# A change to a kernel

A Trainium2 kernel in raw Bass. Each change is traced through the code before it is run; then its result is given, and at the end why.

## The inputs

From the reference program:

~~~python
D_MODEL = 1024
BATCH = 1
SEQ = 256
DEPTH = 2
EPS = 1e-6
GLA_HEADS = 4
GLA_DK = 128
GLA_DV = 256
GLA_GATE_RANK = 16
GLA_GATE_TAU = 16.0
GLA_CHUNK = 64
GLA_PROJ = GLA_HEADS * (2 * GLA_DK + 2 * GLA_DV) + GLA_GATE_RANK
SWA_HEADS = 16
SWA_KV_HEADS = 4
SWA_GROUP = SWA_HEADS // SWA_KV_HEADS
SWA_HEAD_DIM = 64
SWA_WINDOW = 128
SWA_BLOCK = 128
ROT_DIM = SWA_HEAD_DIM // 4
ROPE_THETA = 500000.0
PEER_HEADS = 8
PEER_N_KEYS = 128
PEER_EXPERTS = PEER_N_KEYS * PEER_N_KEYS
PEER_TOPK = 16
PEER_QDIM = 256
PEER_BLOCK = 128
CHUNK = 64
Q_BLOCK = 128
D_FF = 4 * D_MODEL
A_HEADS = 4
A_DQK = 128
A_DV = D_MODEL // A_HEADS
B_HEADS = 8
B_NOPE = 128
B_ROPE = 64
B_VDIM = D_MODEL // B_HEADS
B_QLORA = 384
B_KVLORA = 256
ROPE_THETA_2 = 10000.0
N_A = DEPTH // 2
N_B = DEPTH - N_A
A_PROJ = A_HEADS * (2 * A_DQK + A_DV) + D_MODEL + 2 * A_HEADS
_drawn_inputs = setup_inputs
def setup_inputs(seed=0):
    out = dict(first_inputs(seed))
    for name, value in second_inputs(seed + 1).items():
        if name != "x":
            out[name + "_2"] = value
    return out
def setup_inputs(seed=0):
    import zlib
    import numpy as np
    out = dict(_drawn_inputs(seed))
    spreads = {}
    factors = {'norm_g': 3.314,
     'gla_b_g2': 4.359,
     'gla_norm_g': 7.062,
     'kv_mod_b': 6.407,
     'kv_norm_g': 8.0,
     'swa_sinks': 8.0,
     'mod_b_2': 2.682,
     'norm_g_2': 3.094,
     'a_head_norm_2': 8.0,
     'b_q_norm_2': 8.0,
     'kv_mod_b_2': 8.0,
     'kv_norm_2': 8.0,
     'kv_lora_norm_2': 8.0}
    for name, (base, spread) in spreads.items():
        noise = np.random.default_rng([zlib.crc32(name.encode()), seed]).standard_normal(out[name].shape)
        drawn = base * np.exp(spread * noise) if base else spread * noise
        out[name] = __import__('jax').numpy.asarray(drawn.astype(out[name].dtype))
    for name, factor in factors.items():
        out[name] = (out[name] * factor).astype(out[name].dtype)
    return out
~~~

## The kernel

This version passes the check below. Parts that the changes do not touch are left out, as marked.

~~~python
from contextlib import ExitStack
import numpy as np
import concourse.bass as bass
from concourse import mybir
from concourse.alu_op_type import AluOpType as ALU
ACT = mybir.ActivationFunctionType
AX = mybir.AxisListType.X
F32 = mybir.dt.float32
I32 = mybir.dt.int32
U32 = mybir.dt.uint32
F32R = mybir.dt.float32r
BF16 = mybir.dt.bfloat16
P = 128
D = 1024
DC = D // P
SEQ = 256
# ... lines 17 to 20 left out
BANK = 512
NEG = -1.0e30
H_GLA, DV = 4, 256
GATE_TAU = 16.0
CHUNK = 64
SWA_H, SWA_KV, SWA_D = 16, 4, 64
PEER_H, KEYS, TOPK = 8, 128, 16
N_EXP = KEYS * KEYS
HK = PEER_H * TOPK
LORA_Q, LORA_KV, NOPE, ROPE, MLA_H = 384, 256, 128, 64, 8
FF = 4096
# ... lines 32 to 51 left out
TILE0 = {}
# ... lines 53 to 55 left out
        TILE0[_name] = _at
# ... lines 57 to 91 left out
def build(nc, io, marks):
    new_marks = {}
    with ExitStack() as ctx:
        def sb(name, shape, dt=F32):
            return ctx.enter_context(nc.sbuf_tensor(name, shape, dt))
        def sem(name):
# ... lines 98 to 105 stand in the diff
        cols = sb("cols", [P, N_COLS])
        rows = sb("rows", [P, N_ROWS_KEPT])
        subk = sb("subk", [P, 2, 2, KEYS])
        w_gates = sb("w_gates", [P, DC, 8])
        modc = sb("modc", [P, STRIPS, 8])
        c_act = sb("c_act", [P, 16])
        scale_c = sb("scale_c", [P, 8])
        scale_c2 = sb("scale_c2", [P, 8])
        ident = sb("ident", [P, P])
        ones = sb("ones", [P, P])
        zeros = sb("zeros", [P, P])
        iota = sb("iota", [P, P])
        band = sb("band", [P, 2 * P])
        after = sb("after", [P, 2 * P])
        blockm = sb("blockm", [P, 2 * P])
        upper = sb("upper", [P, P])
        trig = sb("trig", [P, 2, NT, ROT1 + ROT2])
        stat = sb("stat", [P, 64])
        ps = ctx.enter_context(nc.psum_tensor("ps", [P, 8, BANK], F32))
        pos_i = sb("pos_i", [P, 4], I32)
        q_i = sb("q_i", [P, NT * 40], I32)
        split_hi = sb("split_hi", [P, 2, D], F32R)
        split_lo = sb("split_lo", [P, 2, D], F32R)
        with ExitStack() as scope:
# ... lines 130 to 137 stand in the diff
        gate_lo = sb("gate_lo", [P, 2, SEQ], F32R)
        class Area:
            def __init__(self, buf, at=0):
                self.buf, self.at = buf, at
            def take(self, *shape):
                n = int(np.prod(shape))
                ap = self.buf[:, self.at:self.at + n]
                self.at += n
# ... lines 146 to 159 left out
        LAYER = common.at
        kept = gate[:, LAYER:LAYER + NT * D].rearrange("p (a b) -> p a b", a=NT)
        vector_steps, scalar_steps, tensor_steps, gpsimd_steps = (
            sem("vector_steps"), sem("scalar_steps"), sem("tensor_steps"), sem("gpsimd_steps"))
        slab_landed = [[sem(f"slab_landed{j}_{e}") for e in range(2)] for j in range(RING)]
        slab_used = sem("slab_used")
        hi_made, lo_made = sem("hi_made"), sem("lo_made")
        gate_lo_made = sem("gate_lo_made")
        hi_free, lo_free = sem("hi_free"), sem("lo_free")
        banks_free = sem("routes_banks_free")
        x_kept, x_back = sem("x_kept"), sem("x_back")
        sems = {"V": vector_steps, "A": scalar_steps, "T": tensor_steps, "G": gpsimd_steps, "S": slab_used, "L": lo_free}
        inputs_landed = sem("inputs_landed")
        gla_in_landed = sem("gla_inputs_landed")
        head_norm_landed = sem("head_norm_landed")
        first_mod_landed = [[sem(f"first_mod_landed_{q}{k}") for k in range(DC)] for q in ("scalar", "gpsimd")]
        first_mod_used = sem("first_mod_used")
        mod_landed = [sem("mod_landed0"), sem("mod_landed1")]
        mod_used = sem("mod_used")
# ... lines 179 to 188 stand in the diff
            def __init__(self, eng, key):
                self.eng, self.key, self.n, self.seen = eng, key, 0, {}
            def step(self, mark=None):
                self.n += 1
                if mark:
                    new_marks[mark] = (self.key, self.n)
                return 1
            def wait_ge(self, semaphore, value):
                if self.seen.get(id(semaphore), 0) < value:
                    self.seen[id(semaphore)] = value
                    self.eng.wait_ge(semaphore, value)
        def when(mark):
            key, value = marks.get(mark, ("V", 1))
            return sems[key], value
        def slab_done(s, mark=None):
# ... lines 204 to 259 left out
        def strip_sum_tensor(acc, bank, at=0):
# ... lines 261 to 272 left out
        def strip_loads_gpsimd(pool, l):
# ... lines 274 to 276 left out
            pool.wait_ge(u_drained, (l + 1) * 68)
# ... lines 278 to 368 left out
        free = {b: [] for b in range(8)}
        def junk(n, size):
            return xn.rearrange("p a b -> p (a b)")[:, n * size:(n + 1) * size]
        def stats_scalar(a, name, after, src=None, n=D, parts=NT):
# ... lines 373 to 387 left out
        def std_scalar(a, name, parts=NT):
# ... lines 389 to 405 left out
        def turn_tensor(t, name, src, ready, bank=0, chunks=DC):
# ... lines 407 to 419 left out
        def turned_vector(v, name, dst, mul=None, add=None, bank=0, chunks=DC, out=None):
            for c in range(chunks):
                v.wait_ge(*when(f"{name}.turned{c // 2}"))
                src = ps[:, bank + c // 2, (c % 2) * SEQ:(c % 2 + 1) * SEQ]
# ... lines 424 to 436 left out
        def gemm_T(t, name, weights, blocks, chunks, src, ready, bank=0, nbanks=4):
            per = min(blocks, 4 if chunks == 3 else SLAB // (chunks * P))
            for b in range(blocks):
                s = START[weights] + b // per
                w = slab(t, s) if b % per == 0 else ring[:, s % RING, :]
                bk = bank + (b // 2) % nbanks
# ... lines 443 to 445 left out
                for c in range(chunks):
                    for mark in ready(c):
                        t.wait_ge(*when(mark))
                    at = (b % per) * chunks * P + c * P
# ... lines 450 to 457 left out
        def gemm_M(t, name, weights, chunks, per, width, src, ready, bank=0):
# ... lines 459 to 463 left out
            for c in range(chunks):
# ... lines 465 to 468 left out
                for nb in range(nbs):
                    n = min(BANK, width - nb * BANK)
                    at = (c % per) * width + nb * BANK
# ... lines 472 to 482 left out
        def residual_vector(v, name, ready, bank=0, scale=None, returned=0):
# ... lines 484 to 582 left out
        def gla_tensor(t):
# ... lines 584 to 611 left out
            for n in range(NCH - 1):
                i, lo = n // 2, (n % 2) * CHUNK
                bk = 4 + 2 * (n % 2)
# ... lines 615 to 627 left out
            for i in range(NT):
                t.wait_ge(*when(f"gla.masked{i}"))
                t.wait_ge(*when("gla.q_own"))
                for g in range(2):
                    bk = (0 if i == 0 else 2) + g
# ... lines 633 to 659 left out
        def gla_scalar(a):
            for g in range(4):
                a.wait_ge(*when(f"gla_qk.full{g}"))
                dst = (q if g < 2 else k)[:, 2 * (g % 2):2 * (g % 2) + 2, :].rearrange("p a b -> p (a b)")
# ... lines 664 to 692 left out
            for i in range(NT):
                for g in range(2):
                    bk = 2 * i + g
# ... lines 696 to 703 left out
        def gla_vector(v):
# ... lines 705 to 727 left out
            nc.vector.tensor_tensor(restart.rearrange("p (n c) -> p n c", c=CHUNK),
                                    b4[:, :, CHUNK - 1:CHUNK].to_broadcast([P, H_GLA * NCH, CHUNK]), b4,
                                    ALU.subtract).then_inc(vector_steps, v.step("gla.bdec"))
# ... lines 731 to 757 left out
            for n in range(NCH - 1):
                bk = 4 + 2 * (n % 2)
                v.wait_ge(*when(f"gla.kv{n}"))
                for h in range(H_GLA):
                    src = ps[:, bk + h // 2, (h % 2) * DV:(h % 2 + 1) * DV]
                    if n == 0:
                        ins = nc.vector.tensor_copy(state[:, 0, h, :], src)
                    else:
                        at = (n + 1) * CHUNK - 1
# ... lines 767 to 793 left out
        peer_qT = gate[:, LAYER:LAYER + 2 * PEER_H * SEQ].rearrange("p (g n) -> p g n", g=2 * PEER_H)
# ... lines 795 to 806 left out
        assert A.at <= 4224
# ... lines 808 to 815 left out
        PAIR = 2
        selT = take_bf16(2 + W_PARTS, SEQ * PAIR).rearrange("p n (t q) -> p n t q", q=PAIR)
        keys_bf = take_bf16(1, KEYS)[:, 0, :]
        hot_c = [take_bf16(GROUP, KEYS) for _ in range(2)]
# ... lines 820 to 851 stand in the diff
                    if g % 4 == 0:
                        for mark in free[bk]:
                            t.wait_ge(*when(mark))
                        t.wait_ge(*when(f"pq{l}.out{min(7, 2 * (g // 4) + 1)}"))
                    ins = nc.tensor.matmul(ps[:, bk, (g % 4) * KEYS:(g % 4 + 1) * KEYS], peer_qT[:, g, i * P:(i + 1) * P],
                                           subk[:, l, g % 2, :], start=True, stop=True)
                    if g % 4 == 3:
                        ins.then_inc(tensor_steps, t.step(f"sc{l}.full{i}{g // 4}"))
                        free[bk] = [f"sc{l}.out{i}{g // 4}"]
# ... lines 861 to 863 left out
            first_tile = TILE0[f"u{l}"]
            def u_slab(i, j):
                t.eng.wait_ge(u_drained, i * 8 + (l * 68 + j + 1))
                for e in range(2):
                    tile = first_tile + 2 * j + e
                    out = ps[:, j % 4, e * SEQ:(e + 1) * SEQ]
                    t.eng.wait_ge(hi_made, i * 16 + (tile + 1))
                    for part in (hT_hi, hT_lo):
                        for c in range(DC):
                            nc.tensor.matmul(out, split_hi[:, e, c * P:(c + 1) * P], part[:, c, :],
                                             start=(part is hT_hi and c == 0), stop=False)
                    t.eng.wait_ge(lo_made, i * 16 + (tile + 1))
                    for c in range(DC):
                        ins = nc.tensor.matmul(out, split_lo[:, e, c * P:(c + 1) * P], hT_hi[:, c, :],
                                               start=False, stop=(c == DC - 1))
                        if c == 0:
                            ins.then_inc(hi_free, 1)
                    ins.then_inc(lo_free, 1)
            with t.eng.Fori(0, 3) as i:
                for j in range(8):
                    u_slab(i, j)
            for j in range(6):
                u_slab(3, j)
            peer_turn_tensor(t, l)
            for j in range(6, 8):
                u_slab(3, j)
# ... lines 890 to 896 stand in the diff
        def strip_sum(t, chunks_used):
            t.eng.wait_ge(mod_used, chunks_used)
            strip_sum_tensor(mod_acc, 7).then_inc(strip_summed, 1)
        def split_hi_scalar(a, name, i, j, e, per=4):
            tile = TILE0[name] + 2 * j + e
            s = START[name] + j
            slot = s % RING
            if name in ("v0", "v1"):
                a.eng.wait_ge(lo_free, i * (2 * per) + (tile + 1))
                nc.scalar.activation(gate_hi[:, e, :], at(gate, i, 2 * per * SEQ, (2 * j + e) * SEQ, SEQ), ACT.Copy)
            a.eng.wait_ge(slab_landed[slot][e], i * (8 * per) + 16 * (s // RING + 1))
            a.eng.wait_ge(hi_free, i * (2 * per) + (tile + 1))
            nc.scalar.activation(split_hi[:, e, :], ring[:, slot, e * D:(e + 1) * D], ACT.Copy).then_inc(hi_made, 1)
        def split_lo_gpsimd(g, name, i0, i1):
            g.eng.wait_ge(lo_made, i0 * 8 + TILE0[name])
            with g.eng.Fori(i0, i1) as i:
                for j in range(4):
                    slot = (START[name] + j) % RING
                    for e in range(2):
                        tile = TILE0[name] + 2 * j + e
                        g.eng.wait_ge(hi_made, i * 8 + (tile + 1))
                        g.eng.wait_ge(lo_free, i * 8 + (tile + 1))
                        nc.gpsimd.tensor_tensor(split_lo[:, e, :], ring[:, slot, e * D:(e + 1) * D],
                                                split_hi[:, e, :].bitcast(F32), ALU.subtract).then_inc(lo_made, 1)
            g.seen.clear()
        def split_lo_vector(v, name, i, j, e):
            tile = TILE0[name] + 2 * j + e
            v.eng.wait_ge(hi_made, i * 16 + (tile + 1))
            v.eng.wait_ge(lo_free, i * 16 + (tile + 1))
            if name in ("v0", "v1"):
                nc.vector.tensor_tensor(gate_lo[:, e, :], at(gate, i, 16 * SEQ, (2 * j + e) * SEQ, SEQ),
                                        gate_hi[:, e, :].bitcast(F32), ALU.subtract).then_inc(gate_lo_made, 1)
            nc.vector.tensor_tensor(split_lo[:, e, :], ring[:, (START[name] + j) % RING, e * D:(e + 1) * D],
                                    split_hi[:, e, :].bitcast(F32), ALU.subtract).then_inc(lo_made, 1)
        def peer_score_scalar(a, l):
            for e in range(2):
                split_hi_scalar(a, f"peer_q{l}", 0, 0, e)
            a.wait_ge(x_kept, 16 * (l + 1))
            for c in range(DC):
                a.wait_ge(*when(f"n2_{l}.T{c}"))
                nc.scalar.activation(hT_hi[:, c, :], hT[:, c, :], ACT.Copy) \
                    .then_inc(scalar_steps, a.step(f"pq{l}.hi{c}"))
            for g in range(8):
# ... lines 940 to 948 stand in the diff
                    nc.scalar.activation(scores[:, i, 4 * g:4 * g + 4, :].rearrange("p a b -> p (a b)"),
                                         ps[:, 4 + g, :], ACT.Copy).then_inc(scalar_steps, a.step(f"sc{l}.out{i}{g}"))
            for j in range(4):
                nc.scalar.activation(stat[:, 60 + j:61 + j], zeros[:, 0:1], ACT.Copy).then_inc(u_drained, 1)
            def drain(i, j):
# ... lines 954 to 959 stand in the diff
                        split_hi_scalar(a, f"u{l}", i, j, e, 8)
                    if j:
                        drain(i, j - 1)
                    elif not first:
                        drain(i - 1, 7)
                    if j == 4 and isinstance(i, int) and i == 3:
                        a.wait_ge(*when(f"chosen{l}"))
                        w = e_sel[:, 2, :, :].rearrange("p a b -> p (a b)")
                        nc.scalar.activation(w, w, ACT.Exp).then_inc(scalar_steps, a.step(f"weights{l}.exp"))
            step(0, True)
            with a.eng.Fori(1, 3) as i:
# ... lines 971 to 979 stand in the diff
            v.wait_ge(vector_steps, v.n)
            nc.vector.max_index(idx[:, 0:8], vals[:, 0:8], src).then_inc(vector_steps, v.step())
            nc.vector.match_replace(left, vals[:, 0:8], src, -3.0e38).then_inc(vector_steps, v.step())
            v.wait_ge(vector_steps, v.n)
            nc.vector.max(vals[:, 8:16], left).then_inc(vector_steps, v.step())
            v.wait_ge(vector_steps, v.n)
            nc.vector.max_index(idx[:, 8:16], vals[:, 8:16], left).then_inc(vector_steps, v.step())
        def peer_choose_vector(v, l):
            for c in range(DC):
# ... lines 989 to 994 stand in the diff
                for g in range(2 * PEER_H):
                    top16(v, scores[:, i, g, :], s_left, top_v[:, g, :], top_i[:, g, :])
                v.wait_ge(vector_steps, v.n)
                nc.vector.tensor_copy(top_if, top_i).then_inc(vector_steps, v.step())
                for h in range(PEER_H):
                    v.wait_ge(vector_steps, v.n)
                    nc.vector.tensor_tensor(
                        cand.rearrange("p (a b) -> p a b", a=TOPK),
                        top_v[:, 2 * h, :].unsqueeze(2).to_broadcast([P, TOPK, TOPK]),
                        top_v[:, 2 * h + 1, :].unsqueeze(1).to_broadcast([P, TOPK, TOPK]), ALU.add) \
# ... lines 1005 to 1008 left out
                for part, (op, n) in enumerate(((ALU.logical_shift_right, 4), (ALU.bitwise_and, 15))):
# ... lines 1010 to 1013 left out
                    for hh in range(2):
# ... lines 1015 to 1026 left out
                        nc.vector.tensor_reduce(e_sel[:, part, i, cut], match.rearrange("p a b c -> p (a b) c"),
                                                AX, ALU.add).then_inc(vector_steps, v.step())
# ... lines 1029 to 1035 left out
            v.wait_ge(*when(f"weights{l}.exp"))
            nc.vector.tensor_reduce(big, w, AX, ALU.add).then_inc(vector_steps, v.step())
# ... lines 1038 to 1040 left out
            nc.vector.tensor_tensor(w, w, stat[:, 16:32].unsqueeze(2).to_broadcast([P, NT * PEER_H, TOPK]), ALU.mult) \
                .then_inc(vector_steps, v.step(f"weights{l}"))
# ... lines 1043 to 1062 left out
        def peer_turn_tensor(t, l):
            t.wait_ge(*when(f"weights{l}"))
# ... lines 1065 to 1071 left out
        def at(ap2d, i, step, off, n):
            if isinstance(i, int):
                return ap2d[:, i * step + off:i * step + off + n]
            return ap2d[:, bass.ds(i * step + off, n)]
# ... lines 1076 to 1099 left out
        def routes_merge_vector(v, p, i, j):
            v.eng.wait_ge(routes_full, i * 8 + (p * GROUPS + j + 1))
            gv = gate[:, :].rearrange("p (n t) -> p n t", t=SEQ)[:, (p % 2) * HALF:(p % 2 + 1) * HALF, :]
            if isinstance(i, int):
                dst = gv[:, :, 64 * i + 8 * j:64 * i + 8 * j + 8]
            else:
                dst = gv[:, :, bass.ds(i * 64 + 8 * j, 8)]
            nc.vector.tensor_tensor(dst, dst, ps[:, 5 + j % 2, :].rearrange("p (t n) -> p n t", t=8),
                                    ALU.mult).then_inc(banks_free, 1)
        STRIP_CHUNKS = [[0], [1], [2], [3, 4], [5], [6], [7], []]
        def routed_slab_vector(v, name, l, i, j, first, with_strip=False):
            odd = name[0] == "v"
            p = 2 * l + odd
            routes_group_vector(v, p, i, j, first)
            if first and j == 0 and not odd:
                v.eng.wait_ge(lo_made, TILE0[name] + TILES // 2)
            for e in range(2):
# ... lines 1117 to 1128 stand in the diff
            if j == 7:
                strip_store_vector(v, l, i - 2)
        def peer_routes_vector(v, l):
            for name in (f"u{l}", f"v{l}"):
                for j in range(8):
                    routed_slab_vector(v, name, l, 0, j, True)
                for i0, i1 in ((1, 2), (2, 4)):
# ... lines 1136 to 1141 stand in the diff
            def slab(i, j):
                for e in range(2):
                    split_lo_vector(v, f"v{l}", i, j, e)
                strip_part_vector(v, l, i, j)
            with v.eng.Fori(4, 7) as i:
# ... lines 1147 to 1154 left out
        def routes_group_tensor(t, n_group, r):
            t.eng.wait_ge(hot_rows, n_group + 1)
            t.eng.wait_ge(hot_cols, n_group + 1)
            t.eng.wait_ge(banks_free, n_group + 1)
            for n in range(8):
                for m in range(W_PARTS):
                    ins = nc.tensor.matmul(ps[:, 5 + r % 2, n * HALF:(n + 1) * HALF], hot_c[r % 2][:, n, :],
# ... lines 1162 to 1168 stand in the diff
                                     skip_group_check=True)
            first_tile = TILE0[f"v{l}"]
            before = LOOP_STRIPS * DC * l
            def body(i, routes, strip):
                for j in range(8):
# ... lines 1174 to 1177 left out
                    for e in range(2):
                        tile = first_tile + 2 * j + e
                        t.eng.wait_ge(hi_made, i * 16 + (tile + 1))
                        for w, g in ((split_hi, gate_hi), (split_hi, gate_lo), (split_lo, gate_hi)):
                            if g is gate_lo:
                                t.eng.wait_ge(gate_lo_made, i * 16 + (TILES * l + 2 * j + e + 1))
                            if w is split_lo:
                                t.eng.wait_ge(lo_made, i * 16 + (tile + 1))
                            for n in range(NT):
                                for nb in range(2):
# ... lines 1188 to 1190 left out
                                    if n == 0 and nb == 0 and w is split_lo:
                                        ins.then_inc(hi_free, 1)
                        ins.then_inc(lo_free, 1)
# ... lines 1194 to 1205 left out
        def peer_out_scalar(a, l):
            for half in range(2):
                a.eng.wait_ge(banks_free, (2 * l + 1 + half) * GROUPS + 2)
# ... lines 1209 to 1213 left out
        def peer_out_vector(v, l):
            v.eng.wait_ge(strip_stored, (l + 1) * LOOP_STRIPS)
            v.wait_ge(*when(f"peer{l}.full"))
            residual_vector(v, f"peer{l}.res", lambda nb, i: f"peer{l}.full", returned=l + 1)
        def double_norm_vector(v, name, gain, sc, sh, gain2, sc2, sh2, dst2):
# ... lines 1219 to 1221 left out
            nc.vector.scalar_tensor_tensor(out=scale_c[:, :], in0=modc[:, PLACE[sc], :], scalar=1.0, in1=gain,
                                           op0=ALU.add, op1=ALU.mult).then_inc(vector_steps, v.step())
            nc.vector.scalar_tensor_tensor(out=scale_c2[:, :], in0=modc[:, PLACE[sc2], :], scalar=1.0, in1=gain2,
                                           op0=ALU.add, op1=ALU.mult).then_inc(vector_steps, v.step())
# ... lines 1226 to 1228 left out
        def rope_vector(v, buf, i, half, off, tmp):
# ... lines 1230 to 1235 left out
            for dst, a, b in zip(t4, (x1, x2, x2, x1), (c, s, c, s)):
                nc.vector.tensor_tensor(dst, a, b, ALU.mult).then_inc(vector_steps, v.step())
            v.wait_ge(vector_steps, v.n)
            nc.vector.tensor_tensor(x1, t4[0], t4[1], ALU.subtract).then_inc(vector_steps, v.step())
            nc.vector.tensor_tensor(x2, t4[2], t4[3], ALU.add).then_inc(vector_steps, v.step())
        def copy_scalar(a, name, dsts, bank, func=ACT.Copy, width=BANK):
            for n, dst in enumerate(dsts):
                a.wait_ge(*when(f"{name}.full{n}"))
# ... lines 1244 to 1268 left out
        def scores_tensor(t, at_, products, ready):
            for mark in ready:
                t.wait_ge(*when(mark))
            for i in range(NT):
                for g in range(at_.groups[i]):
                    bk = at_.bank["s", i, g]
# ... lines 1275 to 1284 left out
        def values_tensor(t, at_, values):
            nm = at_.name
            for i in range(NT):
                for g in range(at_.groups[i]):
                    bk = at_.bank["t", i, g]
# ... lines 1290 to 1299 left out
                for b in range(2):
                    bk = at_.bank["o", i, b]
# ... lines 1302 to 1312 left out
        def softmax_vector(v, at_, dst, scale, mask, sinks=None):
# ... lines 1314 to 1391 left out
        def swa_tensor(t):
# ... lines 1393 to 1398 left out
            def products(h, i, kt):
                lo = SWA_D * (h // 4 % 2)
# ... lines 1401 to 1453 left out
        def post_scalar(a, name, bank=0):
# ... lines 1455 to 1461 left out
        def post_vector(v, name, gain, g, row_bank, bank=0):
# ... lines 1463 to 1560 left out
        def mlstm_vector(v):
# ... lines 1562 to 1570 left out
            nc.vector.scalar_tensor_tensor(out=ml_lf, in0=ml_g[:, :, 4:8], scalar=0.0, in1=ml_t,
                                           op0=ALU.min, op1=ALU.subtract).then_inc(vector_steps, v.step("ml.lf"))
# ... lines 1573 to 1577 left out
            nc.vector.tensor_tensor(ml_r, ml_g[:, :, 0:4], ml_F, ALU.subtract).then_inc(vector_steps, v.step("ml.r"))
# ... lines 1579 to 1593 left out
            for i in range(NT):
                st = mls.st[:, i]
                nc.vector.tensor_reduce(st[:, MX, 0:4], mls.prob[i], AX, ALU.max).then_inc(vector_steps, v.step())
# ... lines 1597 to 1616 left out
            for i in range(NT):
                st = mls.st[:, i]
                nc.vector.tensor_reduce(st[:, DEN, 0:4], mls.prob[i], AX, ALU.add).then_inc(vector_steps, v.step())
# ... lines 1620 to 1648 left out
        MLP = Area(gate, LAYER)
        hid = MLP.take(4, 2 * SEQ)
        assert MLP.at <= MLP_ROOM
        MLP_STEPS = FF // P // 8
        def mlp_tensor(t, l):
            norm_tensor(t, f"m2_{l}")
            for b in range(4):
                for mark in free[b]:
                    t.wait_ge(*when(mark))
            for c in range(DC):
                t.wait_ge(*when(f"m2_{l}.hi{c}"))
# ... lines 1660 to 1681 stand in the diff
                    t.wait_ge(*when(mark))
            t.eng.wait_ge(mlp_drained, l * 20 + 20)
            free[0] = free[1] = free[2] = free[3] = []
            post_tensor(t, f"f2_{l}", 0)
            def step(i, first):
                for j in range(4):
                    t.eng.wait_ge(hid_made, i * 4 + (l * 16 + j + 1))
                    for e in range(2):
                        tile = TILE0[f"ffn2_{l}"] + 2 * j + e
                        c0 = 2 * j + e
                        t.eng.wait_ge(hi_made, i * 8 + (tile + 1))
                        for w, h in ((split_hi, hid_hi), (split_hi, hid_lo), (split_lo, hid_hi)):
                            if w is split_lo:
                                t.eng.wait_ge(lo_made, i * 8 + (tile + 1))
                            for nb in range(2):
                                for n in range(NT):
                                    src = h[:, 8 * i + c0, n * P:(n + 1) * P]
                                    ins = nc.tensor.matmul(ps[:, 4 + 2 * nb + n, :], src,
                                                           w[:, e, nb * BANK:(nb + 1) * BANK],
                                                           start=(first and c0 == 0 and h is hid_hi and w is split_hi),
                                                           stop=True, skip_group_check=True)
                                    if w is split_lo and nb == 0 and n == 0:
                                        ins.then_inc(hi_free, 1)
                        ins.then_inc(lo_free, 1)
            for i in range(MLP_STEPS):
                step(i, i == 0)
            for n in range(4):
                new_marks[f"f2_{l}.full{n}"] = ("L", 2 + TILE0[f"ffn2_{l}"] + 8 * MLP_STEPS)
                free[4 + n] = [f"f2_{l}.out{n}"]
        def mlp_scalar(a, l, after_):
            norm_scalar(a, f"m2_{l}", [after_])
            for c in range(DC):
                a.wait_ge(*when(f"m2_{l}.T{c}"))
                nc.scalar.activation(mlp_hi[:, c, :], hT[:, c, :], ACT.Copy) \
# ... lines 1716 to 1749 stand in the diff
                        split_hi_scalar(a, f"ffn2_{l}", i, j, e)
            a.seen.clear()
            post_scalar(a, f"f2_{l}", 4)
        def mlp_vector(v, l):
# ... lines 1754 to 1756 left out
            for c in range(DC):
                v.wait_ge(*when(f"m2_{l}.hi{c}"))
                nc.vector.tensor_tensor(mlp_lo[:, c, :], hT[:, c, :], mlp_hi[:, c, :].bitcast(F32), ALU.subtract) \
                    .then_inc(vector_steps, v.step(f"m2_{l}.lo{c}"))
# ... lines 1761 to 1777 stand in the diff
        kvT2 = M_.take(DC, SEQ)
        qa = M_.take(NT, LORA_Q)
        ckv = M_.take(NT, LORA_KV + ROPE)
        qaT = M_.take(3, SEQ)
# ... lines 1782 to 1793 left out
        def mla_tensor(t):
# ... lines 1795 to 1805 left out
            def products(h, i, kt):
                lo = ROPE * (h // 4)
# ... lines 1808 to 1834 left out
        def mla_vector(v):
# ... lines 1836 to 1839 left out
            for cut, n in (((0, 2), LORA_Q), ((2, 4), LORA_KV)):
                nc.vector.tensor_scalar(stat[:, 16 + cut[0]:16 + cut[1]], stat[:, cut[0]:cut[1]], 1.0 / n, EPS,
                                        ALU.mult, ALU.add).then_inc(vector_steps, v.step("mla.var"))
# ... lines 1843 to 1906 left out
        def _(sp):
# ... lines 1908 to 1920 left out
            for k, (a, end, tiles) in enumerate(spans):
# ... lines 1922 to 1928 left out
                with sp.Fori(1, (end - a) // RING) as i:
                    for j in range(RING):
                        for e in range(2):
                            sp.wait_ge(*used_up(a, tiles, i * RING + (j - RING), e))
                            sp.dma_start(ring[:, (a + j) % RING, halves[e]],
                                         io["stream"][bass.ds(i * RING + (a + j), 1), :, halves[e]]
# ... lines 1935 to 1942 left out
            sp.dma_start(io["out"], x[:, :, :]).then_inc(out_written, 16)
            sp.wait_ge(out_written, 16)
        @block.gpsimd
        def _(pool):
# ... lines 1947 to 1953 stand in the diff
                    g.wait_ge(*when(f"n2_{l}.xn{i}"))
                pool.dma_start(io["x_kept"], x[:, :, :]).then_inc(x_kept, 16)
                split_lo_gpsimd(g, f"peer_q{l}", 0, 2)
                split_lo_gpsimd(g, f"u{l}", 0, 8)
                strip_loads_gpsimd(pool, l)
                pool.wait_ge(lo_free, TILE0[f"v{l}"] + 2 + (LAYER + NT * D) // SEQ)
                pool.wait_ge(x_kept, 16 * (l + 1))
                pool.dma_start(kept, io["x_kept"]).then_inc(x_back, 16)
                g.wait_ge(*when(f"peer{l}.full"))
# ... lines 1963 to 2009 left out
def pack(inputs):
# ... lines 2011 to 2032 left out
    parts = {
# ... lines 2034 to 2057 left out
    mod = np.concatenate([strips(g["mod_w"][0]), strips(g["mod_w"][1]), strips(g["kv_mod_w"]),
                          strips(g["mod_w_2"][0]), strips(g["mod_w_2"][1]), strips(g["kv_mod_w_2"])])
# ... lines 2060 to 2095 left out
~~~

## The check

Each version is built for the chip and then run in the instruction-level simulator with its race detector on. The run must end, and the outputs must be finite and agree with the reference within bounds. A version can fail by a data race, a semaphore race, a deadlock, NaN or inf, wrong values, a read of memory that it has not written, or a refusal by the build. The simulator fills memory that was never written with NaN and refuses most reads of bytes that still belong to an earlier tile. The race detector takes semaphore waits and drains, with what follows from them, as order. Queue order serves between TensorE's matmuls and transposes, except in the row-tile case below; on another engine it does not order a compute instruction's write after an earlier compute instruction's read, whatever the distance. It also counts as data races, when nothing orders them, two engines on one PSUM bank and 32-partition quadrant, reads included; two matmuls from different row tiles of one tiling mode into one bank and quadrant; and two Pool instructions in which different Q7 cores both read or both write the same 16 partitions, the cores being counted from each operand's start partition. A wait on an engine's compute instruction covers its earlier compute instructions. Most reads of SBUF or PSUM bytes last written under another tensor's name are refused, padding included.

## Change 1, to the kernel above

~~~diff
--- before.py
+++ after.py
@@ -98,8 +98,9 @@
             return ctx.enter_context(nc.semaphore(name))
         with ExitStack() as scope:
             scope.enter_context(nc.sbuf_tensor("mlp_room", [P, MLP_ROOM], F32))
-            mlp_hi, mlp_lo = (scope.enter_context(nc.sbuf_tensor(n, [P, DC, SEQ], F32R)) for n in ("mlp_hi", "mlp_lo"))
+            mlp_parts = scope.enter_context(nc.sbuf_tensor("mlp_parts", [P, 2, DC, SEQ], F32R))
             hid_hi, hid_lo = (scope.enter_context(nc.sbuf_tensor(n, [P, FF // P, SEQ], F32R)) for n in ("hid_hi", "hid_lo"))
+        mlp_lo, mlp_hi = mlp_parts[:, 0, :, :], mlp_parts[:, 1, :, :]
         gate = sb("gate", [P, KEYS * SEQ])
         ring = sb("ring", [P, RING, SLAB])
         small = sb("small", [P, 4224])
@@ -130,8 +131,8 @@
             hT = scope.enter_context(nc.sbuf_tensor("hT", [P, DC, SEQ], F32))
             x = scope.enter_context(nc.sbuf_tensor("x", [P, NT, D], F32))
         with ExitStack() as scope:
-            hT_lo = scope.enter_context(nc.sbuf_tensor("hT_lo", [P, DC, SEQ], F32R))
-            hT_hi = scope.enter_context(nc.sbuf_tensor("hT_hi", [P, DC, SEQ], F32R))
+            h_parts = scope.enter_context(nc.sbuf_tensor("h_parts", [P, 2, DC, SEQ], F32R))
+        hT_lo, hT_hi = h_parts[:, 0, :, :], h_parts[:, 1, :, :]
         mod_w = sb("mod_w", [P, 2, D])
         mod_acc = sb("mod_acc", [P, D])[:, :]
         gate_hi = sb("gate_hi", [P, 2, SEQ], F32R)
@@ -179,10 +180,11 @@
         strip_added = sem("strip_added")
         strip_summed = sem("strip_summed")
         strip_stored = sem("strip_stored")
-        u_drained = sem("u_drained")
+        u_drained, u_copied, u_added = sem("u_drained"), sem("u_copied"), sem("u_added")
         hot_rows, hot_cols = sem("hot_rows"), sem("hot_cols")
         hot_equal = sem("hot_equal")
         mlp_drained, mlp_squared, hid_made = sem("mlp_drained"), sem("mlp_squared"), sem("hid_made")
+        hid_hi_made = sem("hid_hi_made")
         routes_full = sem("routes_full")
         out_written = sem("out_written")
         class Steps:
@@ -820,32 +822,41 @@
         hot_r = [[take_bf16(GROUP, HALF) for _ in range(W_PARTS)] for _ in range(2)]
         w_left = B.take(SEQ)
         assert B.at <= 4224
-        def split_gemm_T(t, name, weights, blocks, hi, lo, nbanks=4):
+        def tile_by_parts_tensor(t, bank, e, parts, lo_tiles, ready=None):
+            def w(split, c):
+                return split[:, e, c * P:(c + 1) * P]
+            for c in range(DC):
+                if ready is not None:
+                    ready(c)
+                nc.tensor.matmul(ps[:, bank, :].rearrange("p (a n) -> p a n", a=2), w(split_hi, c), parts[:, :, c, :],
+                                 start=(c == 0), stop=False, skip_group_check=True)
+            t.eng.wait_ge(lo_made, lo_tiles)
+            for c in range(DC):
+                ins = nc.tensor.matmul(ps[:, bank, SEQ:2 * SEQ], w(split_lo, c), parts[:, 1, c, :],
+                                       start=False, stop=(c == DC - 1), skip_group_check=True)
+                if c == 0:
+                    ins.then_inc(hi_free, 1)
+            ins.then_inc(lo_free, 1)
+        def parts_sum_vector(dst, bank):
+            src = ps[:, bank:bank + 2, :].rearrange("p a (q n) -> p a n q", q=2)
+            return nc.vector.tensor_reduce(dst.rearrange("p (a n) -> p a n", a=2), src, AX, ALU.add)
+        u_parts = [mod_w[:, n, 0:2 * SEQ].rearrange("p (a n) -> p a n", a=2) for n in range(2)]
+        def split_gemm_T(t, name, weights, blocks, parts):
             for b in range(blocks):
                 tile = TILE0[weights] + b
-                bk = (b // 2) % nbanks
-                out = ps[:, bk, (b % 2) * SEQ:(b % 2 + 1) * SEQ]
-                if b % 2 == 0:
-                    for mark in free[bk]:
-                        t.wait_ge(*when(mark))
+                bk = b % 4
+                for mark in free[bk]:
+                    t.wait_ge(*when(mark))
                 t.eng.wait_ge(hi_made, tile + 1)
-                for part, src in (("hi", hi), ("lo", lo)):
-                    for c in range(DC):
-                        t.wait_ge(*when(f"{name}.{part}{c}"))
-                        nc.tensor.matmul(out, split_hi[:, b % 2, c * P:(c + 1) * P], src[:, c, :],
-                                         start=(src is hi and c == 0), stop=False)
-                t.eng.wait_ge(lo_made, tile + 1)
-                for c in range(DC):
-                    ins = nc.tensor.matmul(out, split_lo[:, b % 2, c * P:(c + 1) * P], hi[:, c, :],
-                                           start=False, stop=(c == DC - 1))
-                    if c == 0:
-                        ins.then_inc(hi_free, 1)
-                ins.then_inc(lo_free, 1)
+                def ready(c):
+                    t.wait_ge(*when(f"{name}.hi{c}"))
+                    t.wait_ge(*when(f"{name}.lo{c}"))
+                tile_by_parts_tensor(t, bk, b % 2, parts, tile + 1, ready)
+                free[bk] = [f"{name}.out{b // 2}"]
                 if b % 2:
                     new_marks[f"{name}.full{b // 2}"] = ("L", 2 + tile + 1)
-                    free[bk] = [f"{name}.out{b // 2}"]
         def peer_score_tensor(t, l):
-            split_gemm_T(t, f"pq{l}", f"peer_q{l}", 2 * PEER_H, hT_hi, hT_lo)
+            split_gemm_T(t, f"pq{l}", f"peer_q{l}", 2 * PEER_H, h_parts)
             for i in range(NT):
                 for g in range(2 * PEER_H):
                     bk = 4 + (4 * i + g // 4) % 4
@@ -890,7 +901,14 @@
             def routed(i):
                 for j in range(8):
                     routes_group_tensor(t, i * 8 + (2 * l * GROUPS + j - GROUPS), j % 2)
-                    u_slab(i, j)
+                    t.eng.wait_ge(u_added, i * 8 + (l * 32 + j - 31))
+                    if j == 1:
+                        t.eng.wait_ge(u_drained, l * 68 + 36)
+                    for e in range(2):
+                        tile = first_tile + 2 * j + e
+                        t.eng.wait_ge(hi_made, i * 16 + (tile + 1))
+                        tile_by_parts_tensor(t, (2 * j + e) % 4, e, h_parts, i * 16 + (tile + 1))
+            t.eng.wait_ge(u_drained, l * 68 + 34)
             with t.eng.Fori(4, 8) as i:
                 routed(i)
             t.seen.clear()
@@ -940,9 +958,6 @@
                 for e in range(2):
                     if g < 7:
                         split_hi_scalar(a, f"peer_q{l}", 0, g + 1, e)
-                a.wait_ge(*when(f"pq{l}.full{g}"))
-                nc.scalar.activation(peer_qT[:, 2 * g:2 * g + 2, :].rearrange("p a b -> p (a b)"),
-                                     ps[:, g % 4, :], ACT.Copy).then_inc(scalar_steps, a.step(f"pq{l}.out{g}"))
             for i in range(NT):
                 for g in range(4):
                     a.wait_ge(*when(f"sc{l}.full{i}{g}"))
@@ -954,6 +969,24 @@
                 a.eng.wait_ge(lo_free, i * 16 + (TILE0[f"u{l}"] + 2 * j + 4))
                 nc.scalar.activation(at(gate, i, 16 * SEQ, 2 * j * SEQ, 2 * SEQ), ps[:, j % 4, :], ACT.Gelu) \
                     .then_inc(u_drained, 1)
+            def late_copy(i, j):
+                a.eng.wait_ge(lo_free, i * 16 + (TILE0[f"u{l}"] + 2 * j + 4))
+                bank = 2 * (j % 2)
+                nc.scalar.activation(u_parts[j % 2], ps[:, bank:bank + 2, 0:SEQ], ACT.Copy).then_inc(u_copied, 1)
+            def late_gelu(i, j):
+                a.eng.wait_ge(u_added, i * 8 + (l * 32 + j - 29))
+                nc.scalar.activation(at(gate, i, 16 * SEQ, 2 * j * SEQ, 2 * SEQ),
+                                     u_parts[j % 2].rearrange("p a n -> p (a n)"), ACT.Gelu).then_inc(u_drained, 1)
+            def late_step(i, first):
+                for j in range(8):
+                    for e in range(2):
+                        split_hi_scalar(a, f"u{l}", i, j, e, 8)
+                    if j == 0 and first:
+                        drain(i - 1, 7)
+                    else:
+                        late_copy(i if j else i - 1, (j - 1) % 8)
+                    if j >= 2 or not first:
+                        late_gelu(i if j >= 2 else i - 1, (j - 2) % 8)
             def step(i, first=False):
                 for j in range(8):
                     for e in range(2):
@@ -971,9 +1004,12 @@
                 step(i)
             a.seen.clear()
             step(3)
-            with a.eng.Fori(4, 8) as i:
-                step(i)
-            drain(7, 7)
+            late_step(4, True)
+            with a.eng.Fori(5, 8) as i:
+                late_step(i, False)
+            late_copy(7, 7)
+            for j in (6, 7):
+                late_gelu(7, j)
             a.seen.clear()
         def top16(v, src, left, vals, idx):
             nc.vector.max(vals[:, 0:8], src).then_inc(vector_steps, v.step())
@@ -989,6 +1025,10 @@
                 v.wait_ge(*when(f"pq{l}.hi{c}"))
                 nc.vector.tensor_tensor(hT_lo[:, c, :], hT[:, c, :], hT_hi[:, c, :].bitcast(F32), ALU.subtract) \
                     .then_inc(vector_steps, v.step(f"pq{l}.lo{c}"))
+            for g in range(8):
+                v.wait_ge(*when(f"pq{l}.full{g}"))
+                parts_sum_vector(peer_qT[:, 2 * g:2 * g + 2, :].rearrange("p a b -> p (a b)"), 2 * (g % 2)) \
+                    .then_inc(vector_steps, v.step(f"pq{l}.out{g}"))
             for i in range(NT):
                 for g in range(4):
                     v.wait_ge(*when(f"sc{l}.out{i}{g}"))
@@ -1117,12 +1157,19 @@
                 split_lo_vector(v, name, i, j + (0 if odd else 32), e)
             if first and j == 1:
                 v.eng.wait_ge(u_drained, (l + 1) * 68 if odd else l * 68 + 4 + 32)
+            if not odd and not (first and j == 0):
+                u_sum_vector(v, l, i if j else i - 1, (j - 1) % 8)
             if j:
                 routes_merge_vector(v, p, i, j - 1)
             elif not first:
                 routes_merge_vector(v, p, i - 1, 7)
             if odd and with_strip:
                 strip_part_vector(v, l, i, j)
+        def u_sum_vector(v, l, i, j):
+            v.eng.wait_ge(u_copied, i * 8 + (l * 32 + j + 1))
+            u = u_parts[j % 2]
+            bank = 2 * (j % 2)
+            nc.vector.tensor_tensor(u, u, ps[:, bank:bank + 2, SEQ:2 * SEQ], ALU.add).then_inc(u_added, 1)
         def strip_part_vector(v, l, i, j):
             for k in STRIP_CHUNKS[j]:
                 strip_chunk_vector(v, l, i * DC - 2 * DC, k, 8 * l)
@@ -1136,6 +1183,8 @@
                     with v.eng.Fori(i0, i1) as i:
                         for j in range(8):
                             routed_slab_vector(v, name, l, i, j, False, i0 == 2)
+                if name[0] == "u":
+                    u_sum_vector(v, l, 3, 7)
                 routes_merge_vector(v, 2 * l + (name[0] == "v"), 3, 7)
             v.eng.wait_ge(lo_free, TILE0[f"v{l}"] + 2 + LAYER // SEQ)
             row_from_col(v, f"g2_{l}", modc[:, PLACE[MOD1[l] + G2], :], 5, "V")
@@ -1162,7 +1211,7 @@
                                            hot_r[r % 2][m][:, n, :], start=(m == 0), stop=(m == W_PARTS - 1))
             ins.then_inc(routes_full, 1)
         def peer_out_tensor(t, l):
-            t.eng.wait_ge(u_drained, (l + 1) * 68)
+            t.eng.wait_ge(u_added, (l + 1) * 32 + 2)
             for b in range(4):
                 for n in range(4):
                     nc.tensor.matmul(ps[:, b, n * P:(n + 1) * P], zeros[:, :], zeros[:, :], start=(n == 0), stop=True,
@@ -1660,22 +1709,11 @@
                 t.wait_ge(*when(f"m2_{l}.lo{c}"))
             with t.eng.Fori(0, MLP_STEPS) as i:
                 for j in range(4):
-                    t.eng.wait_ge(mlp_drained, i * 4 + (l * 20 + j + 1))
+                    t.eng.wait_ge(mlp_drained, i * 4 + (l * 20 + j + 3))
                     for e in range(2):
                         tile = TILE0[f"ffn1_{l}"] + 2 * j + e
-                        out = ps[:, j, e * SEQ:(e + 1) * SEQ]
                         t.eng.wait_ge(hi_made, i * 8 + (tile + 1))
-                        for part in (mlp_hi, mlp_lo):
-                            for c in range(DC):
-                                nc.tensor.matmul(out, split_hi[:, e, c * P:(c + 1) * P], part[:, c, :],
-                                                 start=(part is mlp_hi and c == 0), stop=False)
-                        t.eng.wait_ge(lo_made, i * 8 + (tile + 1))
-                        for c in range(DC):
-                            ins = nc.tensor.matmul(out, split_lo[:, e, c * P:(c + 1) * P], mlp_hi[:, c, :],
-                                                   start=False, stop=(c == DC - 1))
-                            if c == 0:
-                                ins.then_inc(hi_free, 1)
-                        ins.then_inc(lo_free, 1)
+                        tile_by_parts_tensor(t, (2 * j + e) % 4, e, mlp_parts, i * 8 + (tile + 1))
             t.seen.clear()
             for b in range(4, 8):
                 for mark in free[b]:
@@ -1716,34 +1754,22 @@
                     .then_inc(scalar_steps, a.step(f"m2_{l}.hi{c}"))
             for j in range(4):
                 nc.scalar.activation(stat[:, 60 + j:61 + j], zeros[:, 0:1], ACT.Copy).then_inc(mlp_drained, 1)
-            def drain(i, j):
-                a.eng.wait_ge(lo_free, i * 8 + (TILE0[f"ffn1_{l}"] + 2 * j + 4))
-                a.eng.wait_ge(hid_made, i * 4 + (l * 16 + j - 3))
-                nc.scalar.activation(hid[:, j, :], ps[:, j, :], ACT.Relu).then_inc(mlp_drained, 1)
-            def step(i):
+            def hid_hi_scalar(i, j):
+                a.eng.wait_ge(mlp_squared, i * 4 + (l * 16 + j + 1))
+                hi = hid_hi[:, bass.ds(i * 8 + 2 * j, 2), :].rearrange("p a b -> p (a b)")
+                nc.scalar.activation(hi, hid[:, j, :], ACT.Copy).then_inc(hid_hi_made, 1)
+            def step(i, first):
                 for j in range(4):
                     for e in range(2):
                         split_hi_scalar(a, f"ffn1_{l}", i, j, e)
                     if j:
-                        drain(i, j - 1)
-                    else:
-                        drain(i - 1, 3)
-            for j in range(4):
-                for e in range(2):
-                    split_hi_scalar(a, f"ffn1_{l}", 0, j, e)
-                if j:
-                    a.eng.wait_ge(lo_free, TILE0[f"ffn1_{l}"] + 2 * j + 2)
-                    nc.scalar.activation(hid[:, j - 1, :], ps[:, j - 1, :], ACT.Relu).then_inc(mlp_drained, 1)
-            a.eng.wait_ge(lo_free, TILE0[f"ffn1_{l}"] + 10)
-            nc.scalar.activation(hid[:, 3, :], ps[:, 3, :], ACT.Relu).then_inc(mlp_drained, 1)
-            for j in range(4):
-                for e in range(2):
-                    split_hi_scalar(a, f"ffn1_{l}", 1, j, e)
-                if j:
-                    drain(1, j - 1)
-            with a.eng.Fori(2, MLP_STEPS) as i:
-                step(i)
-            drain(MLP_STEPS - 1, 3)
+                        hid_hi_scalar(i, j - 1)
+                    elif not first:
+                        hid_hi_scalar(i - 1, 3)
+            step(0, True)
+            with a.eng.Fori(1, MLP_STEPS) as i:
+                step(i, False)
+            hid_hi_scalar(MLP_STEPS - 1, 3)
             with a.eng.Fori(0, MLP_STEPS) as i:
                 for j in range(4):
                     for e in range(2):
@@ -1761,17 +1787,30 @@
             if l == 0:
                 side_stores_vector(v, "ml", 7)
             post_gain_vector(v, f"f2_{l}", col("norm2", 4 * l + 3), MOD2[l] + G2, 0)
-            with v.eng.Fori(0, MLP_STEPS) as i:
+            def square(i, j):
+                h = hid[:, j, :]
+                v.eng.wait_ge(lo_free, i * 8 + (TILE0[f"ffn1_{l}"] + 2 * j + 4))
+                parts_sum_vector(h, 2 * (j % 2)).then_inc(mlp_drained, 1)
+                v.eng.wait_ge(mlp_drained, i * 4 + (l * 20 + j + 5))
+                nc.vector.scalar_tensor_tensor(out=h, in0=h, scalar=0.0, in1=h, op0=ALU.max, op1=ALU.mult) \
+                    .then_inc(mlp_squared, 1)
+            def low(i, j):
+                hi, lo = (part[:, bass.ds(i * 8 + 2 * j, 2), :].rearrange("p a b -> p (a b)")
+                          for part in (hid_hi, hid_lo))
+                v.eng.wait_ge(hid_hi_made, i * 4 + (l * 16 + j + 1))
+                nc.vector.tensor_tensor(lo, hid[:, j, :], hi.bitcast(F32), ALU.subtract).then_inc(hid_made, 1)
+            for j in range(4):
+                square(0, j)
+                if j:
+                    low(0, j - 1)
+            with v.eng.Fori(1, MLP_STEPS) as i:
                 for j in range(4):
-                    h = hid[:, j, :]
-                    hi, lo = (part[:, bass.ds(i * 8 + 2 * j, 2), :].rearrange("p a b -> p (a b)")
-                              for part in (hid_hi, hid_lo))
-                    v.eng.wait_ge(mlp_drained, i * 4 + (l * 20 + 4 + j + 1))
-                    nc.vector.tensor_tensor(h, h, h, ALU.mult).then_inc(mlp_squared, 1)
-                    v.eng.wait_ge(mlp_squared, i * 8 + (l * 32 + 2 * j + 1))
-                    nc.vector.tensor_copy(hi, h).then_inc(mlp_squared, 1)
-                    v.eng.wait_ge(mlp_squared, i * 8 + (l * 32 + 2 * j + 2))
-                    nc.vector.tensor_tensor(lo, h, hi.bitcast(F32), ALU.subtract).then_inc(hid_made, 1)
+                    square(i, j)
+                    if j:
+                        low(i, j - 1)
+                    else:
+                        low(i - 1, 3)
+            low(MLP_STEPS - 1, 3)
             v.seen.clear()
             post_rest_vector(v, f"f2_{l}", 0, bank=4)
         M_ = Area(gate, LAYER)
@@ -1947,7 +1986,7 @@
             g = Steps(pool, "G")
             constants_gpsimd(g)
             first_mod_loads(pool, range(2, FIRST_STRIPS))
-            for free_at_first in (hi_free, lo_free, banks_free):
+            for free_at_first in (hi_free, lo_free, banks_free, u_added):
                 pool.sem_inc(free_at_first, 2)
             for l in range(2):
                 for i in range(NT):
~~~

### Trace

1. Hunks in order.
- `mlp_hi`/`mlp_lo` become halves of `mlp_parts`; `hT_lo`/`hT_hi` become halves of `h_parts` (0 = lo, 1 = hi).
- New semaphores `u_copied`, `u_added`, `hid_hi_made`.
- `tile_by_parts_tensor` gives each tile one bank; `parts_sum_vector` reduces two banks; `u_parts` are two 2 KiB views in `mod_w`; `split_gemm_T` uses bank `b % 4`.
- `routed` has new waits and banks `(2j+e) % 4`.
- Scalar: peer_q drains removed; `late_copy`, `late_gelu`, `late_step` added for slabs of i = 4..7.
- Vector: peer_q sums, `u_sum_vector`, and a tail sum before the last merge. `peer_out_tensor` waits on `u_added`.
- MLP: Vector sums, applies relu and squares; Scalar makes `hid_hi`; Vector makes `hid_lo`.
- Pool also increments `u_added` by 2.

2. Arithmetic of a tile. The first pass multiplies `w(split_hi, c)` by `parts[:, :, c, :]`, which is 2×256 = 512 columns and exactly one bank. Columns 0:256 hold hi·lo and columns 256:512 hold hi·hi. The second pass adds lo·hi into 256:512 with `start=False`. Only c = 0 has `start=True`, so the bits of the second half stay set after it. `parts_sum_vector` views two banks as `p a n q` and reduces q, giving [P, 2, 256]. The values are right.

3. Are the peer_q banks reused safely? Pair g uses banks `2 * (g % 2)` and the next. Tile b waits on `free[bk]`, which is `out{b//2}` of the pair two before, now marked by Vector after the sum. `full{g}` is `("L", 2 + tile + 1)` for the odd tile, so both tiles are done. Later score waits name `pq.out`, whose new key V is recorded by `v.step`. This holds.

4. MLP counts, l = 0. Slab s waits for `mlp_drained` ≥ s + 3: slab 0 for 3, slab 2 for 5 (four initial increments plus sum 0), and slab 15 for 18. Sum s waits for `lo_free` through tile 2s+1. Can Scalar's four initial increments mix with Vector's? Slab 0 also waits for `hi_made`, raised by a Scalar instruction behind those four, so they are covered. Vector waits for s + 5 before its in-place relu-square. The final 20 matches `l * 20 + 20`.

5. MLP reuse of `hid[:, j]`. `low(i-1, j)` waits for `hid_hi_made`, so the Scalar read is finished before the next sum. Vector's own read in `low` is followed, before `square(i, j)` writes again, by a wait on a later Vector instruction: for j = 3, `low(i-1, 3)` precedes `square(i, 1)`, whose `mlp_drained` wait covers it. This closes.

6. `u_drained` and `u_added`, l = 0. `u_drained` gets 4 + 32 drains + 32 `late_gelu` = 68. The wait for 34 means slabs 0..29 are drained, freeing banks 0 and 1; the wait for 36 at j = 1 frees 2 and 3. Tensor asks `u_added` ≥ 32 + j - 31: 1, 2, 3, and at i = 7, j = 7 it asks 32. Sum k brings it to 3 + k, so slab 2 waits for sum 0. `late_gelu(4,0)` asks 3. `u_sum_vector` with Vector's i = 0, j = 0 asks `u_copied` ≥ 1. Layer 1 shifts all by 32 or 68. There is no deadlock: `late_copy(j-1)` needs only slab j-1 and the split for slab j.

7. Who owns the bytes of `u_parts`? It is cut from `mod_w`, allocated just after `with ExitStack() as scope:` around `h_parts` has closed. The closed scope releases 2·8·256·4 = 16,384 bytes per partition. What follows is `mod_w` 8,192, `mod_acc` 4,096, `gate_hi` 2,048 and `gate_lo` 2,048, exactly 16,384. Is this an overlay in fact? The preceding scope holds `hT` and `x`, again 16,384 bytes, and Scalar waits for `x_kept` before writing `hT_hi`, as it must if `hT_hi` lies on `x`. `strip_loads_gpsimd` likewise holds its `mod_w` loads until `u_drained` reaches `(l + 1) * 68`, the end of every u slab. So `mod_w` occupies the bytes of `h_parts[:, 0]`, which is `hT_lo`.

8. What do the copies hit? `u_parts[0]` is bytes 0..2047, so `hT_lo` chunks 0 and 1 (1,024 bytes each). `u_parts[1]` is bytes 4096..6143, so chunks 4 and 5. `routed` runs `tile_by_parts_tensor(..., h_parts, ...)` for every slab of i = 4..7, and each tile reads `parts[:, :, c, :]` for c = 0..7, those chunks included.

9. First trip. `late_copy(4, 0)` waits for `lo_free` through slab 0's two tiles, so slab 0's reads are over. It then writes chunks 0 and 1. Tensor slab 1 waits for `u_added` ≥ 2, which Pool's initial increment already gives, for `u_drained` ≥ 36, which `drain(3, 7)` gives before the copy, and for `hi_made`, raised by splits issued before the copy. The routes group ahead of it waits on `hot_rows`, `hot_cols` and `banks_free`; the last needs no copy yet, and the printed `u_sum_vector` for slab 0 comes after Vector's slab-1 splits. Nothing printed orders Scalar's write against slab 1's reads of the same bytes, in either direction.

10. Later trips. Slab 2 waits for sum 0, hence for copy 0, so it surely reads chunks 0 and 1 as last written under the name `mod_w`. That would be refused as another tensor's data, and would be wrong values on the chip. It comes after the unordered pair of step 9.

11. A second place: Scalar's own reuse of `u_parts`. `late_gelu(j-2)` reads `u_parts[j % 2]`; in the next trip `late_copy(j)` writes it. The waits between are `slab_landed` and `hi_free` for the splits of slab j+1 and `lo_free` for slab j, whose `hi_made` increments were issued before that `late_gelu`. None of the printed waits covers the Gelu's read, and queue order on Scalar does not order a write after a read. This is also a race, met two slabs later.

12. `u_sum_vector` has one PSUM input and one SBUF input, legal under the PSUM page (memories/02-psum.md) of the Trainium skill. Its banks are protected by `u_copied` before and `u_added` after, so no bank conflict arises there.

13. Weighing. The counts and arithmetic hold, but the temporary placed in `mod_w` lies on live `hT_lo`. The earliest conflict is `late_copy(4, 0)` against slab 1's matmuls, unordered on every schedule; the Scalar reuse race follows. The rival label is the refused read under another name, if copy 0 lands before slab 1 reads and that check speaks first. The forecast is a data race.

Verdict before the run: it fails with a data race (chance of passing: 4 in 100).

### Result

The version read memory that it had not written, or went out of bounds.

~~~text
RuntimeError: Attempt to read data for sbuf tensor h_parts (id: 37) accessed memory that's potentially conflicting with
  - mod_w (line 96, 
~~~

## Trying a fix

Steps 7 to 10 found it: the cut message names `h_parts` (id: 37) as read and `mod_w` as the conflicting owner. Step 11's reuse race has the same source. A repair needs bytes free of live data; each slab's destination in `gate` suits, since the replaced drain wrote there under the same wait.

~~~diff
--- before.py
+++ after.py
@@ -841,5 +841,9 @@
             src = ps[:, bank:bank + 2, :].rearrange("p a (q n) -> p a n q", q=2)
             return nc.vector.tensor_reduce(dst.rearrange("p (a n) -> p a n", a=2), src, AX, ALU.add)
-        u_parts = [mod_w[:, n, 0:2 * SEQ].rearrange("p (a n) -> p a n", a=2) for n in range(2)]
+        def u_place(i, j):
+            tiles = gate[:, :].rearrange("p (n t) -> p n t", t=SEQ)
+            if isinstance(i, int):
+                return tiles[:, i * 16 + 2 * j:i * 16 + 2 * j + 2, :]
+            return tiles[:, bass.ds(i * 16 + 2 * j, 2), :]
         def split_gemm_T(t, name, weights, blocks, parts):
             for b in range(blocks):
@@ -973,9 +977,9 @@
                 a.eng.wait_ge(lo_free, i * 16 + (TILE0[f"u{l}"] + 2 * j + 4))
                 bank = 2 * (j % 2)
-                nc.scalar.activation(u_parts[j % 2], ps[:, bank:bank + 2, 0:SEQ], ACT.Copy).then_inc(u_copied, 1)
+                nc.scalar.activation(u_place(i, j), ps[:, bank:bank + 2, 0:SEQ], ACT.Copy).then_inc(u_copied, 1)
             def late_gelu(i, j):
                 a.eng.wait_ge(u_added, i * 8 + (l * 32 + j - 29))
                 nc.scalar.activation(at(gate, i, 16 * SEQ, 2 * j * SEQ, 2 * SEQ),
-                                     u_parts[j % 2].rearrange("p a n -> p (a n)"), ACT.Gelu).then_inc(u_drained, 1)
+                                     at(gate, i, 16 * SEQ, 2 * j * SEQ, 2 * SEQ), ACT.Gelu).then_inc(u_drained, 1)
             def late_step(i, first):
                 for j in range(8):
@@ -1168,5 +1172,5 @@
         def u_sum_vector(v, l, i, j):
             v.eng.wait_ge(u_copied, i * 8 + (l * 32 + j + 1))
-            u = u_parts[j % 2]
+            u = u_place(i, j + 32)
             bank = 2 * (j % 2)
             nc.vector.tensor_tensor(u, u, ps[:, bank:bank + 2, SEQ:2 * SEQ], ALU.add).then_inc(u_added, 1)
~~~

Copy, sum and Gelu now work in place on the slab's own 512 columns of `gate`, so `hT_lo` stays whole and no temporary is reused. Vector counts i from 0, hence `j + 32`: 64 tiles on. Merges in the u phase touch only tiles 0 to 63. No counts or space totals change. The risks are the register-held slice and a fault in left-out lines or the later MLP part, hidden until now; they seem smaller than the evidence for the cure. Chance of passing: 77 in 100.

The patched version passed the check.

The pass confirms that copy, sum and Gelu can work in place in `gate`. It cures both faults, since each slab has its own 512 columns, and adds no wait and gives up no overlap. "Step 11's reuse race has the same source" is false: that race came from reusing two slots with no wait on the Gelu's read, wherever they lay. No run tested that part alone, and the patched version was not run on a chip.

## Why change 1 failed

The deciding rule is the check's: most reads of SBUF or PSUM bytes last written under another tensor's name are refused. The wait for the first sum, `u_added` ≥ 3 at slab 2, forces such a read on every schedule.

A chip would be harmed too: later tiles would multiply unrelated PSUM sums as the low part of h.

Before the change `drain` wrote each result straight into `gate`, with no scratch space, and `strip_loads_gpsimd` protected `hT_lo` by waiting for `u_drained` at `(l + 1) * 68` before its loads.

The trace in hindsight. Steps 7 to 10 reached the cause; step 13 gave it the wrong label. It put the unordered pair at slab 1 first, as if the race report had to precede the refused read. Nothing printed ranks those two checks. Step 10 had already found that the read after the foreign write is forced, and the check text has a clause for exactly that read. The missing order at slab 1 is real in the printed waits, but the message does not report it.

Step 11's second fault, a later `late_copy` over bytes that `late_gelu` may still be reading, was not reported either.

To carry over. When a change takes scratch space from a buffer allocated after a closed scope, lay the two out in bytes and find the last read of the scoped tensor. If a wait forces a read of the shared bytes after the scratch write, with no write under the reader's own name between them, weigh the refused read under another name as the label, even where an unordered pair lies nearby.
